# A change to a kernel

A Trainium2 kernel in raw Bass. Each change is traced through the code before it is run; then its result is given, and at the end why.

## The inputs

From the reference program:

~~~python
D_MODEL = 1024
BATCH = 1
SEQ = 256
DEPTH = 2
DEC_BATCH = 1
DEC_SEQ = 32
PAST_LEN = 512
CHUNK = 64
N_A = DEPTH // 2
N_B = DEPTH - N_A
HEAD_DIM = 64
N_HEADS = D_MODEL // HEAD_DIM
DECAY_LORA = 64
AAA_LORA = 64
GATE_LORA = 128
N_GROUPS = 4
EXP_PER_GROUP = 4
N_EXPERTS = N_GROUPS * EXP_PER_GROUP
EXP_HIDDEN = 256
TOP_K_INNER = 2
Q_BLOCK = 128
FORGET_BIAS = 2.0
ALPHA = (2.0 * DEPTH) ** 0.25
BETA = (8.0 * DEPTH) ** -0.25
LN_EPS = 1e-5
GN_EPS = 64e-5
F32 = jnp.float32
kernel_name = 'yoco_rwkv7_fox_hmoe_step'
~~~

The reference program's inputs, by name, type and shape:

~~~text
x_prompt: float32 [1, 256, 1024]
x_sample: float32 [1, 32, 1024]
state_shift: float32 [1, 1, 1024]
state_wkv: float32 [1, 1, 16, 64, 64]
cache_k: float32 [1, 512, 16, 64]
cache_v: float32 [1, 512, 16, 64]
cache_logf: float32 [1, 512, 16]
c_prompt: float32 [1, 1024]
c_sample: float32 [1, 1024]
ada_w: float32 [2, 1024, 6144]
ada_b: float32 [2, 6144]
ln_g: float32 [2, 2, 1024]
ln_b: float32 [2, 2, 1024]
a_mu: float32 [1, 6, 1024]
a_w_rkv: float32 [1, 3, 1024, 1024]
a_w0: float32 [1, 1024]
a_w1: float32 [1, 1024, 64]
a_w2: float32 [1, 64, 1024]
a_a0: float32 [1, 1024]
a_a1: float32 [1, 1024, 64]
a_a2: float32 [1, 64, 1024]
a_g1: float32 [1, 1024, 128]
a_g2: float32 [1, 128, 1024]
a_k_k: float32 [1, 1024]
a_k_a: float32 [1, 1024]
a_r_k: float32 [1, 16, 64]
a_lnx_g: float32 [1, 1024]
a_lnx_b: float32 [1, 1024]
a_w_o: float32 [1, 1024, 1024]
kv_w: float32 [1024, 2048]
f_w: float32 [1024, 16]
f_b: float32 [16]
b_wq: float32 [1, 1024, 1024]
b_wo: float32 [1, 1024, 1024]
rg_w: float32 [2, 1024, 4]
rg_b: float32 [2, 4]
re_w: float32 [2, 1024, 16]
re_b: float32 [2, 16]
exp_wg: float32 [2, 16, 1024, 256]
exp_wu: float32 [2, 16, 1024, 256]
exp_wd: float32 [2, 16, 256, 1024]
~~~

## The kernel

This version passes the check below. Parts that the changes do not touch are left out, as marked.

~~~python
from contextlib import ExitStack
import concourse.bass as bass
import numpy as np
from concourse import mybir
F32 = mybir.dt.float32
I32 = mybir.dt.int32
ALU = mybir.AluOpType
ACT = mybir.ActivationFunctionType
AX = mybir.AxisListType.X
P = 128
D, KT = 1024, 8
TP, TS = 256, 32
T = TP + TS
NTT = 3
TOK = (128, 128, 32)
# ... lines 16 to 18 left out
NG, EPG, NE = 4, 4, 16
FH = 256
C = 64
TROWS = 384
JMAX = 8
# ... lines 24 to 29 stand in the diff
ACOL = KT * T
GC = 2 * T
NGRP = 4
WCOL = KT * 512
ECOL = KT * 512 + 2 * D
NSLOT = 4
ADA_SLOTS = 24
ADA_TURN = 4
ADA_TURNS = ADA_SLOTS // ADA_TURN
# ... lines 39 to 41 left out
VEC = {n: i * KT for i, n in enumerate(
# ... lines 43 to 57 left out
class Chain:
    def __init__(self, eng, sem):
        self.eng, self.sem, self.base, self.k, self.turn, self.per = eng, sem, 0, 0, None, 0
    def did(self, ins):
        self.k += 1
        return ins.then_inc(self.sem, 1)
    def settle(self):
        at = self.base + self.k
        self.eng.wait_ge(self.sem, at if self.turn is None else self.turn * self.per + at)
    def link(self, ins):
        self.did(ins)
        self.settle()
    def until(self, mark):
        self.eng.wait_ge(self.sem, self.base + mark)
# ... lines 72 to 106 left out
        self.at = {}
# ... lines 108 to 124 left out
    before, last = {}, {}
    for job, b0 in BANK.items():
        banks = range(b0, b0 + (2 if job[:-1] == "KR" else 1))
        before[job] = sorted({last[b] for b in banks if b in last})
# ... lines 129 to 163 left out
    before, last = {}, {}
    for job, b0 in ABANK.items():
        banks = range(b0, b0 + (2 if job[:-1] in ("S", "SS", "ST") else 1))
        before[job] = sorted({last[b] for b in banks if b in last})
# ... lines 168 to 171 left out
def build(nc, I, O):
    ctx = ExitStack()
    with ctx:
# ... lines 175 to 188 left out
        TBL = sb("TBL", [P, NE * 4], I32)
        IDXJ = [sb(f"IDXJ{b}", [P, 4], I32) for b in range(2)]
        JI = [sb(f"JI{i}", [1, 28], I32) for i in range(2)]
# ... lines 192 to 198 left out
        arena = sb("arena", [P, ARENA])
        ps = ctx.enter_context(nc.psum_tensor("ps", [P, 8, 512], F32))
# ... lines 201 to 204 left out
        def cut(a, n):
            assert a + n <= ARENA, (a, n, ARENA)
            return arena[:, a:a + n]
        def act_flat(i):
            return cut(i * ACOL, ACOL)
        def acts(i):
            return act_flat(i).rearrange("p (k t) -> p k t", k=KT)
# ... lines 212 to 214 left out
        def co(name, rows=P, cols=P):
            return con[0:rows, CONST[name]:CONST[name] + cols]
        ident, ones = co("ident"), co("ones")
# ... lines 218 to 233 left out
        zsum_, ssum, lnm2 = (lnw[:, i * T:(i + 1) * T] for i in range(3))
        lnmu, lnr = zsum_, ssum
# ... lines 236 to 242 left out
        at = [10 * ACOL]
        def take(n):
            at[0] += n
            return cut(at[0] - n, n)
# ... lines 247 to 270 left out
        def wkv_tokens(i):
            return (TP, TS) if i == 0 else ((i - 1) * C, C)
# ... lines 273 to 276 left out
        at = [7 * ACOL]
        vt = take(2 * D).rearrange("p (j d) -> p j d", j=2)
        vtS = take(D)
        Pp = [[take(384) for _ in range(2)] for _ in range(2)]
        PT = [[take(384) for _ in range(2)] for _ in range(2)]
        Ps, PsT, PsT5 = ([take(n) for _ in range(2)] for n in (NKEY, 512, 128))
        CK, CV = ([take(1024) for _ in range(2)] for _ in range(2))
        sm = take(32)
        nF = take(T)
        nFS = take(NKEY)
        clf, lfo = take(PAST), take(T)
        lft = [take(T) for _ in range(3)]
        assert at[0] <= 14 * ACOL
        fw = cut(2 * ACOL + 6 * D, KT * 80)
        A_Q, A_KO, A_VO, A_O = 4, 3, 5, 1
        er = [cut(ARENA - 512 - (s + 1) * ECOL, ECOL) for s in range(NSLOT)]
        assert ARENA - 512 - NSLOT * ECOL >= 6 * ACOL and ARENA - 512 - ECOL >= 14 * ACOL
        ewgu = [e[:, 0:WCOL].rearrange("p (k n) -> p k n", k=KT) for e in er]
        ewd = [e[:, WCOL:ECOL].rearrange("p (f n) -> p f n", f=2) for e in er]
        at = [2 * ACOL]
        SEL = [take(NTT * 4 * C) for _ in range(2)]
        htok = take(3 * D).rearrange("p (i d) -> p i d", i=3)
        at = [2 * ACOL]
        zin = take(6 * D).rearrange("p (i r d) -> p i r d", i=3, r=2)
        at = [5 * ACOL]
        RT = take(16 * NTT * 16).rearrange("p (a b) -> p a b", a=16)
        JT = take(8 * JMAX * 16).rearrange("p (a b) -> p a b", a=8)
        LG = take(NTT * 20).rearrange("p (i n) -> p i n", i=NTT)
        lgf = take(T)[0:20]
        assert at[0] <= 6 * ACOL
        at = [2 * ACOL]
        xselT = [take(512) for _ in range(2)]
        ysel = [take(512) for _ in range(NSLOT)]
        yselJ = [take(512) for _ in range(2)]
        hsil, hid, hidT = ([take(P) for _ in range(2)] for _ in range(3))
        assert at[0] <= 5 * ACOL
        def ada_buf(turn, j):
            if turn == 0:
                return cut((6 * ACOL, 6 * ACOL + WCOL, 3 * ACOL, 11 * ACOL)[j], WCOL)
            if turn == 3:
                return er[0][:, 0:WCOL] if j == ADA_TURN - 1 else cut(ARENA - 512 - NSLOT * ECOL + j * WCOL, WCOL)
# ... lines 318 to 324 stand in the diff
            lora2_done lora2_act kk_sq norm_mm norm_root bc_mm kk_ready ka_ready decay_ready pre_ready prod_ready norm_inv bonus_mm bonus_done
# ... lines 326 to 332 stand in the diff
            o_ydve o_scat o_over z_in0 z_in1 zsum zt_mm zt_free
            fw_in attn_small f_mm f_act f_neg f_scan nf_ready kv_out logf_out g_in0 g_in1 att_mm att_dve att_act
            out_done o_free passed dve_ch act_ch pool_ch""".split()
# ... lines 336 to 339 left out
        def constant(eng):
            eng.sem_inc(s["passed"], 1)
        def further(eng, layer):
            n = eng.value_load(JI[layer][0:1, 24:25], min_val=0, max_val=JMAX // 2)
            before = eng.value_load(JI[0][0:1, 24:25], min_val=0, max_val=JMAX // 2) if layer else 0
            return n, before
        @block.sync
        def _(sp):
            sp.dma_start(vec[:], I["vecs"]).then_inc(s["consts_in"], 16)
            sp.dma_start(con[:], I["consts"]).then_inc(s["consts_in"], 16)
            sp.dma_start(small[:], I["small"]).then_inc(s["consts_in"], 16)
            sp.dma_start(act_flat(A_X), I["x"]).then_inc(s["x_in"], 16)
            def weights(slot, j):
                sp.dma_start(wslot[j].rearrange("p k n -> p (k n)"),
                             I["w"][bass.ds(slot, 1)].rearrange("a p n -> p (a n)")).then_inc(wready[j], 16)
# ... lines 355 to 357 left out
            def ada_weights(turn, j):
                sp.dma_start(ada_buf(turn, j), I["w"][turn * ADA_TURN + j]).then_inc(s[f"ada_in{j}"], 16)
# ... lines 360 to 363 left out
            sp.dma_start(lw, I["lora"]).then_inc(s["lora_in"], 16)
# ... lines 365 to 367 left out
            for turn in (1, 2):
                for j in range(ADA_TURN):
                    if turn > 1 or j:
                        sp.wait_ge(s["ada_done"], turn * ADA_TURN + j)
                    ada_weights(turn, j)
            sp.wait_ge(s["ada_done"], 3 * ADA_TURN)
# ... lines 374 to 381 left out
            def gate_up_dma(e, layer):
                sp.dma_start(er[e % NSLOT][:, 0:WCOL], I["experts"][e + layer * NE][:, 0:WCOL])\
                    .then_inc(s[f"e_in{e % NSLOT}"], 16)
            def down_dma(e, layer):
                sp.dma_start(er[e % NSLOT][:, WCOL:ECOL], I["experts"][e + layer * NE][:, WCOL:ECOL])\
                    .then_inc(s[f"e_dn{e % NSLOT}"], 16)
            def moe_loads(layer):
                sp.dma_start(rw[:], I["rw"][layer]).then_inc(s["rw_in"], 16)
# ... lines 390 to 400 left out
                for e in range(NSLOT, NE):
                    sp.wait_ge(s["gu_mm"], layer * NE + e - NSLOT + 1)
                    gate_up_dma(e, layer)
                    sp.wait_ge(s["dn_mm"], layer * NE + e - NSLOT + 1)
# ... lines 405 to 407 left out
                with sp.If(np_ > 0):
                    with sp.Fori(0, np_) as j:
                        sp.wait_ge(s["o_dn"], (before + j) * 2 + AHEAD)
                        for b in range(2):
                            sp.wait_ge(s["dn_mm"], (layer + 1) * NE - NSLOT + 1 + b)
# ... lines 413 to 426 stand in the diff
            for piece in range(4 * ADA_TURN, ADA_SLOTS):
                if piece > 4 * ADA_TURN:
                    sp.wait_ge(s["ada_done"], piece)
                ada_weights(piece // ADA_TURN, piece % ADA_TURN)
            half(7, 0)
            sp.wait_ge(s["ada_done"], ADA_SLOTS)
            moe_loads(1)
            sp.wait_ge(s["x_ready"], 4 * KT)
# ... lines 435 to 442 left out
        def _(pe):
            mm = nc.tensor.matmul
# ... lines 445 to 463 left out
            def ada_slot(turn, j):
                pe.wait_ge(s[f"ada_in{j}"], 16 * (turn + 1))
                if turn in (2, 4, 5) and j == 0:
                    pe.wait_ge(s["mod_ready"], turn * ADA_TURN)
                if turn == 4 and j == 0:
                    pe.wait_ge(s["f_neg"], 1)
                buf = ada_buf(turn, j)
                w = buf.rearrange("p (k q n) -> p k q n", k=2, q=4)
                for k in range(2):
                    for q in range(4):
                        last = mm(ps[32 * q:32 * q + 32, ADA_BANK[turn], :], c2[:, 2 * j + k, :], w[:, k, q, :],
                                  start=j == 0 and k == 0, stop=j == ADA_TURN - 1 and k == 1)
                last.then_inc(s["ada_done"], 1)
            def ada_columns(turn):
                pe.wait_ge(s["ada_rows"], turn + 1)
                if turn:
                    pe.wait_ge(s["mod_ready"], turn * ADA_TURN)
# ... lines 481 to 526 left out
            project(0, mixed(0), ready=lambda k: pe.wait_ge(s["mix_ready"], k + 1))
# ... lines 528 to 658 left out
            for k in range(KT):
# ... lines 660 to 662 left out
                mm(ps[:, k % 4, 0:T], co("bones"), acts(A_A)[:, k, :], start=True, stop=True)\
                    .then_inc(s["bonus_mm"], 1)
            pe.wait_ge(s["bonus_done"], KT)
            for k in range(KT):
                if k >= 4:
                    pe.wait_ge(s["gn_cent"], k - 3)
                mm(ps[:, k % 4, 0:T], co("bmean"), acts(A_Y)[:, k, :], start=True, stop=True)\
# ... lines 670 to 672 left out
            for k in range(KT):
                if k >= 4:
                    pe.wait_ge(s["gn_rstd"], k - 3)
                mm(ps[:, k % 4, 0:T], co("bmean"), acts(A_A)[:, k, :], start=True, stop=True)\
# ... lines 677 to 692 stand in the diff
                for k in range(KT):
                    pe.wait_ge(s["h_ready"], H0 + 2 * KT * layer + k + 1)
                    pe.wait_ge(s["hs_ready"], KT * layer + k + 1)
                    last = mm(ps[0:20, 0, 0:T], r[:, k, :], Hh[:, k, :], start=k == 0, stop=k == KT - 1)
                last.then_inc(s["lg_mm"], 1)
                pe.wait_ge(s["lg_act"], layer + 1)
                for i, n in enumerate(TOK):
                    last = tr(ps[0:n, 1, i * 20:(i + 1) * 20], lgf[:, i * P:i * P + n], 20)
                last.then_inc(s["lg_t"], 1)
                for i, n in enumerate(TOK):
# ... lines 703 to 708 left out
                mask = RT[:, 8, :].rearrange("p (i e) -> p i e", i=3)
                for i, n in enumerate(TOK):
                    o = ps[:, 0, i * 16:(i + 1) * 16]
                    for i2 in range(i):
                        mm(o, ones, mask[:, i2, :], start=i2 == 0, stop=False)
# ... lines 714 to 733 stand in the diff
                    return last
                def gate_up(slot, b):
                    for k in range(KT):
                        o = k % 4 * P + k // 4 * C
                        for j in range(2):
                            last = mm(ps[64 * j:64 * j + 64, 2 + b, 0:256], xselT[b][:, o:o + C],
# ... lines 740 to 743 left out
                def down(slot, b):
                    for f in range(2):
                        for n in range(2):
                            last = mm(ps[64 * n:64 * n + 64, 4 + b, :], hidT[b][:, f * C:(f + 1) * C],
# ... lines 748 to 750 left out
                def step_t(e):
                    pe.wait_ge(s[f"gath{e % NSLOT}"], 16 * (layer * NE // NSLOT + e // NSLOT + 1))
                    rows_in(xsel[e % NSLOT], e % 2).then_inc(s["xt_mm"], 1)
                def step_u(e):
                    pe.wait_ge(s[f"e_in{e % NSLOT}"], 16 * (layer * NE // NSLOT + e // NSLOT + 1))
                    pe.wait_ge(s["xt_act"], n0 + e + 1)
                    gate_up(e % NSLOT, e % 2).then_inc(s["gu_mm"], 1)
# ... lines 758 to 760 left out
                def step_d(e):
                    pe.wait_ge(s["ht2_ready"], n0 + e + 1)
                    pe.wait_ge(s[f"e_dn{e % NSLOT}"], 16 * (layer * NE // NSLOT + e // NSLOT + 1))
                    if n0 + e >= 2:
                        pe.wait_ge(s["y_dve"], n0 + e - 1 + AHEAD)
                    down(e % NSLOT, e % 2).then_inc(s["dn_mm"], 1)
                step_t(0)
                for e in range(NE):
# ... lines 769 to 774 stand in the diff
                step_d(NE - 1)
                pe.wait_ge(s["jobs_ready"], layer + 1)
                np_, base = further(pe, layer)
                with pe.If(np_ > 0):
                    with pe.Fori(0, np_) as j:
# ... lines 780 to 790 left out
                        pe.wait_ge(s["y_dve"], (layer + 1) * NE + AHEAD)
                        pe.wait_ge(s["o_ydve"], n * 2 + AHEAD)
                        for b in range(2):
# ... lines 794 to 802 stand in the diff
                        pe.wait_ge(s["zsum"], 2 * layer + k // 4 + 1)
                    if c >= 4:
                        pe.wait_ge(s["zt_free"], c - 3)
# ... lines 806 to 818 stand in the diff
            fwv = fw.rearrange("p (k n) -> p k n", k=KT)
            for k in range(KT):
                last = mm(ps[0:80, 7, 0:T], fwv[:, k, :], X[:, k, :], start=k == 0, stop=k == KT - 1)
# ... lines 822 to 824 left out
            Q, Kf, Vf = acts(A_Q), acts(A_KO), acts(A_VO)
            n16 = (slice(0, 16), slice(64, 80))
            def attend(job):
# ... lines 828 to 831 left out
                if name[:3] == "ada":
                    ada_slot(t, int(name[3]))
# ... lines 834 to 935 left out
        def _(dve):
            V = nc.vector
            ch = Chain(dve, s["dve_ch"])
            did, settle, link = ch.did, ch.settle, ch.link
# ... lines 940 to 972 left out
            dve.wait_ge(s["mod_ready"], ADA_TURN)
# ... lines 974 to 976 left out
            dve.sem_inc(s["mod_go"], 1)
# ... lines 978 to 1007 left out
            dve.sem_inc(s["decay_ready"], 1)
# ... lines 1009 to 1021 left out
            for k in range(KT):
# ... lines 1023 to 1025 left out
                dve.sem_inc(s["kk_ready"], 1)
                did(V.tensor_tensor(B[:, k, :], KK[:, k, :], A[:, k, :], ALU.mult))
            settle()
            dve.sem_inc(s["pre_ready"], 1)
            def chunk_mask(name):
                return bc(con[:, CHUNK[name]:CHUNK[name] + 64], 1, [P, KT, 64])
            def wkv(job):
                name, i = job[:-1], int(job[-1])
                if name == "mod":
                    parts(i)
                    if i == 2:
                        dve.wait_ge(s["mod_ready"], 3 * ADA_TURN)
# ... lines 1038 to 1055 left out
                elif name in ("D", "E16", "E32"):
                    made("L")
                    out, mask = {"D": ("Da", "d16"), "E16": ("E16", "e16"), "E32": ("E32", "e32")}[name]
# ... lines 1059 to 1080 left out
                elif name in ("KQ", "RK"):
# ... lines 1082 to 1084 left out
                    a, mask = {"KQ": (0, "up64"), "RK": (1, "upi64")}[name]
# ... lines 1086 to 1111 left out
            dve.sem_inc(s["prod_ready"], 1)
            for k in range(KT):
# ... lines 1114 to 1116 left out
                dve.sem_inc(s["bonus_done"], 1)
                did(V.tensor_scalar(K[:, k, :], K[:, k, :], v("lnx_b", k), None, ALU.add))
            for k in range(KT):
# ... lines 1120 to 1122 left out
                dve.sem_inc(s["gn_cent"], 1)
            mark = {}
            for i in range(KT + 2):
                for step, k in enumerate((i, i - 1, i - 2)):
# ... lines 1127 to 1131 left out
                    elif step == 1:
                        ch.until(mark[0, k])
                        did(V.scalar_tensor_tensor(Y[:, k, :], Y[:, k, :], v("lnx_g", k), K[:, k, :],
                                                   ALU.mult, ALU.add))
                    else:
                        ch.until(mark[1, k])
# ... lines 1138 to 1156 stand in the diff
                                                   Z[:, k, a:b], ALU.mult, ALU.add))
                    settle()
                    dve.sem_inc(freed, 1)
# ... lines 1160 to 1165 stand in the diff
                dve.wait_ge(s["ln_mu"], n + 1)
                dve.wait_ge(s["ln_sq"], KT * (n + 1))
                for k in range(2):
                    center(k)
                dve.wait_ge(s["ln_m2"], n + 1)
                dve.wait_ge(s["ln_var"], n + 1)
                link(V.scalar_tensor_tensor(lnr, ps[:, 5, 0:T], LN_EPS, lnm2, ALU.add, ALU.subtract))
# ... lines 1173 to 1190 stand in the diff
                did(V.tensor_copy(L3[0:TS, 2, :], ps[0:TS, 1, 40:60]))
                settle()
                gl = L3[:, :, 0:NG]
                def row(i, n):
                    return RT[:, i, 0:NTT * n].rearrange("p (i n) -> p i n", i=NTT)
                def col(i, j):
                    return RT[:, i, NTT * j:NTT * (j + 1)]
                def b3(x, n):
                    return bc(x, 2, [P, NTT, n])
                def first_max(vals, n, mx, eq, out, cn, vm):
                    link(V.tensor_reduce(mx, vals, AX, ALU.max))
                    link(V.tensor_tensor(eq, vals, b3(mx, n), ALU.is_equal))
                    link(V.tensor_tensor(eq, eq, bc(cn, 1, [P, NTT, n]), ALU.mult))
# ... lines 1204 to 1208 left out
                mask, posE, pr = row(8, NE), row(9, NE), row(10, NE)
                first_max(gl, NG, gmax, eq4, gsel, c4, vm)
                link(V.tensor_tensor(ex, gl, b3(gmax, NG), ALU.subtract))
                dve.sem_inc(s["rt_exp_in"], 1)
# ... lines 1213 to 1222 left out
                dve.sem_inc(s["rt_exp_in"], 1)
                link(V.tensor_tensor(mask, oh1, oh2, ALU.add))
                dve.sem_inc(s["mask_ready"], 1)
# ... lines 1226 to 1240 left out
                link(V.scalar_tensor_tensor(place, ps[:, 0, 0:48].rearrange("p (i e) -> p i e", i=NTT), 1.0, mask,
                                            ALU.add, ALU.mult))
                def select(g):
                    if 4 * layer + g >= 2:
                        dve.wait_ge(s["sel_mm"], 4 * layer + g - 1)
                    n4 = [P, NTT, 4, C]
                    V.tensor_tensor(SEL[g % 2].rearrange("p (i e j) -> p i e j", i=NTT, e=4),
# ... lines 1248 to 1270 stand in the diff
                    dve.wait_ge(s["tbl_scat"], 96)
                for r, (oh, w) in enumerate(((oh1, w1), (oh2, w2_))):
                    link(V.tensor_tensor(pr, oh, posE, ALU.mult))
# ... lines 1274 to 1277 left out
                    settle()
                dve.sem_inc(s["ent_ready"], 1)
                cnt = JT[0:1, 7, 0:16]
                J = [JT[0:1, i, 0:16] for i in range(3)]
                link(V.tensor_scalar(J[0], cnt, float(C), None, ALU.is_gt))
                for n in range(2, 5):
                    link(V.scalar_tensor_tensor(J[0], cnt, float(n * C), J[0], ALU.is_gt, ALU.add))
# ... lines 1285 to 1306 left out
                dve.sem_inc(s["jobs_ready"], 1)
# ... lines 1308 to 1320 left out
                def step_d(e):
                    dve.wait_ge(s["dn_mm"], n0 + e + 1)
                    if n0 + e >= NSLOT:
                        dve.wait_ge(s[f"z_scat{e % NSLOT}"], 16 * ((n0 + e) // NSLOT))
                    weighted(e % 2, ysel[e % NSLOT], TBL[:, 4 * e + 2:4 * e + 3]).then_inc(s["y_dve"], 1)
                for e in range(NE):
                    step_u(e)
# ... lines 1328 to 1333 stand in the diff
                    with dve.Fori(0, np_) as j:
                        n = base + j
                        for b in range(2):
# ... lines 1337 to 1346 left out
                for h in range(2):
                    c = slice(h * 512, (h + 1) * 512)
                    dve.wait_ge(s[f"z_in{h}"], 48 * (layer + 1))
# ... lines 1350 to 1352 left out
                    dve.sem_inc(s["zsum"], 1)
# ... lines 1354 to 1359 left out
            dve.wait_ge(s["mod_ready"], 4 * ADA_TURN)
            one_more((1, 1))
            dve.sem_inc(s["mod_go"], 1)
            dve.wait_ge(s["f_mm"], 1)
            link(V.tensor_scalar(lft[0][0:80, :], ps[0:80, 7, 0:T], small[0:80, 0:1], None, ALU.add))
            dve.sem_inc(s["f_neg"], 1)
            dve.wait_ge(s["f_act"], 1)
            link(V.scalar_tensor_tensor(lfo[0:80, :], lft[0][0:80, :], 0.0, lft[1][0:80, :], ALU.min, ALU.subtract))
            dve.sem_inc(s["f_scan"], 1)
# ... lines 1369 to 1380 left out
            dve.sem_inc(s["nf_ready"], 1)
# ... lines 1382 to 1438 left out
        def _(act):
            Ac = nc.scalar.activation
            ch = Chain(act, s["act_ch"])
            did, settle, link = ch.did, ch.settle, ch.link
            act.wait_ge(s["consts_in"], 48)
            Ac(csig[:], vec[:, VEC_C:VEC_C + 2 * KT], ACT.Sigmoid).then_inc(s["csig_done"], 1)
            def rows_of(turn):
                if turn:
                    act.wait_ge(s["ada_t"], turn + AHEAD)
                act.wait_ge(s["ada_done"], (turn + 1) * ADA_TURN)
# ... lines 1449 to 1543 left out
            def layer_norm(n):
                Z, layer = acts(ZB[n]), n // 2
                for k in range(KT):
                    act.wait_ge(s["z_ready"], KT * n + k + 1)
                    Ac(acts(SQB[n])[:, k, :], Z[:, k, :], ACT.Square).then_inc(s["ln_sq"], 1)
                act.wait_ge(s["ln_mean"], n + 1)
                Ac(lnmu, ps[:, 4, 0:T], ACT.Copy).then_inc(s["ln_mu"], 1)
                act.wait_ge(s["ln_mu"], n + 1)
                Ac(lnm2, lnmu, ACT.Square).then_inc(s["ln_m2"], 1)
                act.wait_ge(s["ln_inv"], n + 1)
                Ac(lnr, lnr, ACT.Sqrt).then_inc(s["ln_rstd"], 1)
                for k in range(KT):
                    act.wait_ge(s["u_ready"], KT * n + k + 1)
                    if n % 2:
                        Ac(X[:, k, :], Z[:, k, :], ACT.Identity, scale=v(f"g{layer}1", k), bias=v(f"b{layer}1", k))\
                            .then_inc(s["x_ready"], 1)
# ... lines 1560 to 1562 left out
            def moe(layer):
# ... lines 1564 to 1578 left out
                Ac(RT[:, 15, 21:24], RT[:, 15, 18:21], ACT.Exp).then_inc(s["rt_exp_out"], 1)
# ... lines 1580 to 1608 left out
                for i in range(NSLOT):
                    act.wait_ge(s[f"z_scat{i}"], 16 * (n0 + NE) // NSLOT)
                zr = zbuf[layer].rearrange("(r t h) d -> t r h d", r=2, h=2)
                for h in range(2):
                    for i, n in enumerate(TOK):
                        act.dma_start(zin[0:n, i, :, h * 512:(h + 1) * 512], zr[i * P:i * P + n, :, h, :])\
                            .then_inc(s[f"z_in{h}"], 16)
# ... lines 1616 to 1625 left out
            act.wait_ge(s["x_ready"], 2 * KT)
# ... lines 1627 to 1632 left out
            Ac(lft[1][0:80, :], lft[1][0:80, :], ACT.Ln, bias=ones[0:80, 0:1]).then_inc(s["f_act"], 1)
# ... lines 1634 to 1699 left out
        def _(pool):
            Pl = nc.gpsimd
            for n in ONE_AHEAD:
                pool.sem_inc(s[n], AHEAD)
            Pl.dma_start(ENT[:], I["ent"]).then_inc(s["tbl_fill"], 16)
            for layer in range(2):
                Pl.dma_start(tbl[layer], I["tbl0"]).then_inc(s["tbl_fill"], 16)
# ... lines 1707 to 1712 left out
            def wkv(job):
# ... lines 1714 to 1721 left out
                elif name == "rx":
                    pool.wait_ge(s["wkv_act"], ACT_TURN.after(i, "e3"))
                    ins = Pl.tensor_tensor(B["rx"][:, :, 0:n], acts(A_R)[:, :, t0:t0 + n], B["rx"][:, :, 0:n], ALU.mult)
                else:
                    pool.wait_ge(s["wkv_dve"], DVE_TURN.after(i, "D"))
                    ins = Pl.tensor_tensor(B["X"], B["Da"], bc64(con[:, CHUNK["id64"]:CHUNK["id64"] + 64]), ALU.add)
# ... lines 1728 to 1731 left out
            Pl.dma_start(stS.rearrange("p k n -> p (k n)"), I["state"]).then_inc(s["st_in"], 16)
            for job in WKV_POOL:
                wkv(job)
            for n, i in (("swkv", 0), ("pwkv", 4)):
                pool.wait_ge(s["wkv_dve"], DVE_TURN.after(i, "S"))
                Pl.dma_start(O[n], state_out(i).rearrange("p k n -> p (k n)")).then_inc(s["st_out"], 16)
# ... lines 1738 to 1747 stand in the diff
                    pool.wait_ge(s["u_ready"], KT * n + k + 1)
                    Pl.tensor_scalar(Hh[:, k, TP:T], Z[:, k, TP:T], folded(layer, 0, k, 1), folded(layer, 1, k, 1),
                                     ALU.mult, ALU.add).then_inc(s["hs_ready"], 1)
                for k in range(KT):
                    Pl.tensor_scalar(X[:, k, :], Z[:, k, :], v(f"g{layer}0", k), v(f"b{layer}0", k), ALU.mult, ALU.add)\
                        .then_inc(s["x_ready"], 1)
            def moe(layer):
                def places():
                    pool.wait_ge(s["tbl_fill"], 48)
                    pool.wait_ge(s["ent_ready"], layer + 1)
                    for r in range(2):
                        for i, n in enumerate(TOK):
                            Pl.indirect_dma_start(out=tbl[layer],
# ... lines 1761 to 1765 left out
                def gather(x, idx, done):
                    Pl.indirect_dma_start(out=x, out_offset=None, in_=hbuf[layer],
                                          in_offset=bass.IndirectOffsetOnAxis(ap=idx, axis=0),
                                          bounds_check=2 * T - 1, oob_is_err=False).then_inc(done, 16)
                def scatter(y, idx, done):
                    Pl.indirect_dma_start(out=zbuf[layer],
                                          out_offset=bass.IndirectOffsetOnAxis(ap=idx, axis=0),
                                          in_=y, in_offset=None,
                                          bounds_check=4 * T - 1, oob_is_err=False).then_inc(done, 16)
                n0 = layer * NE
                def fetch(e):
                    if e >= NSLOT:
                        pool.wait_ge(s["xt_mm"], n0 + e - NSLOT + 1)
                    gather(xsel[e % NSLOT], TBL[:, 4 * e:4 * e + 1], s[f"gath{e % NSLOT}"])
                def send(e):
                    pool.wait_ge(s["y_dve"], n0 + e + 1 + AHEAD)
                    scatter(ysel[e % NSLOT], TBL[:, 4 * e + 1:4 * e + 2], s[f"z_scat{e % NSLOT}"])
                def fetch_jobs(j, n):
                    for b in range(2):
                        row = pool.value_load(JI[layer][0:1, bass.ds(j * 2 + (12 + b), 1)], min_val=0,
                                              max_val=NE * TROWS - C)
                        for h in range(2):
                            Pl.dma_start(IDXJ[b][64 * h:64 * h + 64], tbl[layer][bass.ds(row, C), 4 * h:4 * h + 4])\
                                .then_inc(s["oidx"], 16)
                    pool.wait_ge(s["oidx"], n * 64 + 64 * (layer + 1))
                    constant(pool)
# ... lines 1792 to 1804 stand in the diff
                    if e == 2:
                        pool.wait_ge(s["tbl_scat"], 96 * (layer + 1))
                        pool.wait_ge(s["jobs_ready"], layer + 1)
# ... lines 1808 to 1813 stand in the diff
                    with pool.Fori(0, np_) as j:
                        n = base + j
                        for b in range(2):
# ... lines 1817 to 1820 left out
                        pool.sem_inc(s["o_free"], 1)
                        fetch_jobs(j + 1, n + 1)
                for b in range(2):
                    pool.wait_ge(s[f"o_gath{b}"], (np_ + base) * 16 + 16 * (layer + 1))
                    pool.sem_inc(s["o_over"], 1)
            layer_norm(0)
            moe(0)
            layer_norm(1)
            pool.wait_ge(s["x_ready"], 2 * KT)
            Pl.dma_start(clf[0:16, :], I["clf"]).then_inc(s["attn_small"], 16)
            for g in range(NGRP):
                if g >= 2:
                    pool.wait_ge(s["att_mm"], APE_TURN.after(g - 2, "SO"))
                for dst, src in ((CK, "ck"), (CV, "cv")):
                    Pl.dma_start(dst[g % 2], I[src][g]).then_inc(s[f"g_in{g % 2}"], 16)
# ... lines 1836 to 1838 left out
def kernel(x_prompt, x_sample, state_shift, state_wkv, cache_k, cache_v, cache_logf, c_prompt,
# ... lines 1840 to 1935 left out
    arrays, I = {}, {}
    for n, a in A.items():
# ... lines 1938 to 1941 left out
        I[n] = nc.dram_tensor("in_" + n, a.shape, mybir.dt.from_np(a.dtype), kind="ExternalInput").ap()
# ... lines 1943 to 1957 left out
~~~

## The check

Each version is built for the chip and then run in the instruction-level simulator with its race detector on. The run must end, and the outputs must be finite and agree with the reference within bounds. A version can fail by a data race, a semaphore race, a deadlock, NaN or inf, wrong values, a read of memory that it has not written, or a refusal by the build. The simulator fills memory that was never written with NaN and refuses most reads of bytes that still belong to an earlier tile. The race detector takes semaphore waits and drains, with what follows from them, as order. Queue order serves between TensorE's matmuls and transposes, except in the row-tile case below; on another engine it does not order a compute instruction's write after an earlier compute instruction's read, whatever the distance. It also counts as data races, when nothing orders them, two engines on one PSUM bank and 32-partition quadrant, reads included; two matmuls from different row tiles of one tiling mode into one bank and quadrant; and two Pool instructions in which different Q7 cores both read or both write the same 16 partitions, the cores being counted from each operand's start partition. A wait on an engine's compute instruction covers its earlier compute instructions. Most reads of SBUF or PSUM bytes last written under another tensor's name are refused, padding included.

## Change 1, to the kernel above

~~~diff
--- before.py
+++ after.py
@@ -24,6 +24,7 @@
 NO_ROW = 4000
 BIG = 1e30
 AHEAD = 1
+OWN = 5
 ALPHA = 4.0 ** 0.25
 DECAY = float(np.exp(-0.5))
 LN_EPS, GN_EPS = 1e-5, 64e-5
@@ -318,7 +319,7 @@
             return ring[:, 0:WCOL] if turn < 3 else er[0][:, 0:WCOL]
         xsel = [ring[:, WCOL + n * 512:WCOL + (n + 1) * 512] for n in range(NSLOT)]
         xselJ = [ring[:, WCOL + n * 512:WCOL + (n + 1) * 512] for n in range(NSLOT, NSLOT + 2)]
-        ZB, SQB = (4, 5, 4, 5), (5, 1, 5, 1)
+        ZB, SQB = (4, 5, 4, 5), (3, 1, 3, 1)
         names = """consts_in x_in lora_in rw_in wready0 wready1
             ada_in0 ada_in1 ada_in2 ada_in3 mod_go xx_edge ada_done ada_rows ada_t csil_ready
             csig_done mod_ready h_ready mix_ready tile_done tile_free shift_out lora1_done lora1_act
@@ -326,7 +327,7 @@
             st_in st_out
             wkv_mm wkv_dve wkv_act wkv_pool
             gn_mean gn_cent gn_sq gn_var gn_rstd yo_ready
-            z_ready ln_sum ln_ssum ln_sq ln_mean ln_mu ln_m2 ln_var ln_inv ln_rstd u_ready x_ready hs_ready
+            z_ready ln_sum ln_ssum ln_cent ln_sq ln_mean ln_mu ln_m2 ln_var ln_inv ln_rstd u_ready x_ready hs_ready
             lg_mm lg_act lg_t ht_mm ht_evac hbuf_out rt_exp_in rt_exp_out mask_ready pos_mm
             jobs_ready ent_ready tbl_fill tbl_scat sel_ready sel_mm tbl_ready cnt_mm e_in0 e_in1 e_in2 e_in3 e_dn0 e_dn1 e_dn2 e_dn3 gath0 gath1 gath2 gath3 xt_mm gu_mm silu_done
             xt_act hid_ready ht2_mm ht2_ready dn_mm y_dve z_scat0 z_scat1 z_scat2 z_scat3 o_in0 o_in1 oidx o_gath0 o_gath1 o_xt_mm o_xta o_gu o_silu o_hid o_ht_mm o_ht o_dn
@@ -413,14 +414,13 @@
                             ej = sp.value_load(JI[layer][0:1, bass.ds(j * 2 + b, 1)], min_val=0, max_val=NE - 1)
                             expert_dma(b, ej, layer, s[f"o_in{b}"])
             moe_loads(0)
+            for h in range(2):
+                sp.wait_ge(s[f"z_in{h}"], 48)
             half(4, 0)
-            sp.wait_ge(s["dn_mm"], NE)
-            for j in range(ADA_TURN - 1):
-                ada_weights(3, j)
-            sp.wait_ge(s["zsum"], 2)
             sp.wait_ge(s["o_over"], 2)
             half(4, 1)
-            ada_weights(3, ADA_TURN - 1)
+            for j in range(ADA_TURN):
+                ada_weights(3, j)
             for n in range(10, 14):
                 half(n // 2, n % 2)
             sp.wait_ge(s["tile_done"], 48)
@@ -677,16 +677,20 @@
                     .then_inc(s["gn_var"], 1)
             project(3, lambda k: acts(A_KK)[:, k, :], ready=lambda k: pe.wait_ge(s["yo_ready"], k + 1))
             def layer_norm(n):
+                if n % 2:
+                    add_squares(n, KT - 2)
                 pe.wait_ge(s["ln_sum"], n + 1)
                 mm(ps[:, 4, 0:T], co("mean"), zsum_, start=True, stop=False)
                 pe.wait_ge(s["z_ready"], KT * (n + 1))
                 mm(ps[:, 4, 0:T], co("mean"), acts(ZB[n])[:, KT - 1, :], start=False, stop=True)\
                     .then_inc(s["ln_mean"], 1)
-                pe.wait_ge(s["ln_ssum"], n + 1)
-                mm(ps[:, 5, 0:T], co("mean"), ssum, start=True, stop=False)
-                pe.wait_ge(s["ln_sq"], KT * (n + 1))
-                mm(ps[:, 5, 0:T], co("mean"), acts(SQB[n])[:, KT - 1, :], start=False, stop=True)\
-                    .then_inc(s["ln_var"], 1)
+                if not n % 2:
+                    pe.wait_ge(s["ln_ssum"], n // 2 + 1)
+                    mm(ps[:, 5, 0:T], co("mean"), ssum, start=True, stop=False)
+                add_squares(n, KT - 1).then_inc(s["ln_var"], 1)
+            def add_squares(n, k):
+                pe.wait_ge(s["ln_sq"], KT * n + k + 1)
+                return mm(ps[:, 5, 0:T], co("mean"), acts(SQB[n])[:, k, :], start=k == 0, stop=k == KT - 1)
             def moe(layer):
                 pe.wait_ge(s["rw_in"], 16 * (layer + 1))
                 r = rw[:].rearrange("p (k n) -> p k n", k=KT)
@@ -714,20 +718,22 @@
                     last = mm(o, co("up")[0:n, :], mask[0:n, i, :], start=i == 0, stop=True)
                 last.then_inc(s["pos_mm"], 1)
                 pe.wait_ge(s["ht_evac"], 6 * (layer + 1))
-                for i, n in enumerate(TOK):
-                    last = mm(ps[:, 6, 448:464], ones[0:n, :], mask[0:n, i, :], start=i == 0, stop=i == 2)
-                last.then_inc(s["cnt_mm"], 1)
                 val = VAL[:].rearrange("p (i e c) -> p i e c", i=NTT, e=NE)
-                for g in range(4):
+                def tables(g):
                     pe.wait_ge(s["sel_ready"], 4 * layer + g + 1)
                     sel = SEL[g % 2].rearrange("p (i e j) -> p i e j", i=NTT, e=4)
                     for e4 in range(4):
                         e = 4 * g + e4
                         for i, n in enumerate(TOK):
                             for r in HALF:
-                                last = mm(ps[r, 6 if g == 0 else 7, 4 * e:4 * e + 3], sel[0:n, i, e4, :],
+                                last = mm(ps[r, 6 + g % 2, 4 * e:4 * e + 3], sel[0:n, i, e4, :],
                                           val[0:n, i, e, :], start=i == 0, stop=i == 2)
                     last.then_inc(s["sel_mm"], 1)
+                tables(0)
+                for i, n in enumerate(TOK):
+                    last = mm(ps[:, 7, 448:464], ones[0:n, :], mask[0:n, i, :], start=i == 0, stop=i == 2)
+                last.then_inc(s["cnt_mm"], 1)
+                tables(1)
                 def rows_in(x, b):
                     for q in range(4):
                         last = tr(ps[:, b, q * P:(q + 1) * P], x[:, q * P:(q + 1) * P], P)
@@ -769,6 +775,8 @@
                     if e + 1 < NE:
                         step_t(e + 1)
                     step_u(e)
+                    if e < 2:
+                        tables(2 + e)
                     if e:
                         step_d(e - 1)
                     step_h(e)
@@ -794,9 +802,6 @@
                             pe.wait_ge(s["o_ht"], n * 2 + b + 1)
                             down(b, b).then_inc(s["o_dn"], 1)
                     pe.wait_ge(s["o_ydve"], (np_ + base) * 2 + AHEAD)
-                if layer == 0:
-                    for j in range(ADA_TURN - 1):
-                        ada_slot(3, j)
                 for k in range(KT):
                     c = layer * KT + k
                     if k % 4 == 0:
@@ -806,13 +811,15 @@
                     for i, n in enumerate(TOK):
                         last = tr(ps[:, k % 4, i * P:i * P + n], zin[0:n, i, 0, k * P:(k + 1) * P], n)
                     last.then_inc(s["zt_mm"], 1)
+                    if k > 1:
+                        add_squares(2 * layer + 1, k - 2)
             layer_norm(0)
             moe(0)
             layer_norm(1)
             def last_of_turn(tile):
-                if tile == 2:
-                    ada_slot(3, ADA_TURN - 1)
-                if tile == 3:
+                if tile < ADA_TURN:
+                    ada_slot(3, tile)
+                if tile == 4:
                     ada_columns(3)
             project(4, lambda k: X[:, k, :], ready=lambda k: pe.wait_ge(s["x_ready"], KT + k + 1), then=last_of_turn)
             pe.wait_ge(s["fw_in"], 16)
@@ -1138,19 +1145,19 @@
                         V.tensor_tensor(KK[:, k, :], Y[:, k, :], G[:, k, :], ALU.mult).then_inc(s["yo_ready"], 1)
                     mark[step, k] = ch.k
             def scaled_x(n):
+                if n:
+                    dve.wait_ge(s["x_ready"], KT * n)
                 link(V.tensor_scalar(act_flat(ZB[n]), act_flat(A_X), ALPHA, None, ALU.mult))
             def residual(n, layer, comp, tiles, freed, first):
                 Z = acts(ZB[n])
                 if not n % 2:
                     scaled_x(n)
                 for k in range(KT):
-                    if k == 2:
-                        did(V.tensor_tensor(zsum_, Z[:, 0, :], Z[:, 1, :], ALU.add))
-                    elif k > 2:
-                        did(V.tensor_tensor(zsum_, zsum_, Z[:, k - 1, :], ALU.add))
-                    if k == KT - 1:
-                        settle()
-                        dve.sem_inc(s["ln_sum"], 1)
+                    if k > 1 and not n % 2:
+                        did(V.tensor_tensor(zsum_, Z[:, 0, :] if k == 2 else zsum_, Z[:, k - 1, :], ALU.add))
+                        if k == KT - 1:
+                            settle()
+                            dve.sem_inc(s["ln_sum"], 1)
                     dve.wait_ge(tiles, first + k + 1)
                     for st, (a, b) in enumerate(STREAMS):
                         did(V.scalar_tensor_tensor(Z[:, k, a:b], ps[:, k % 4, a:b], m(layer, comp, k, st),
@@ -1160,6 +1167,10 @@
                     dve.sem_inc(s["z_ready"], 1)
             def layer_norm(n):
                 Z, cent = acts(ZB[n]), []
+                if not n % 2:
+                    dve.wait_ge(s["ln_sq"], KT * n + 1)
+                    for x in (LG, RT, JI[n // 2][:]):
+                        did(V.memset(x, 0))
                 def center(k):
                     did(V.tensor_tensor(Z[:, k, :], Z[:, k, :], lnmu, ALU.subtract))
                     cent.append(ch.k)
@@ -1173,18 +1184,17 @@
                 link(V.tensor_scalar(lnr, lnr, LN_EPS, None, ALU.max))
                 V.reciprocal(lnr, lnr).then_inc(s["ln_inv"], 1)
                 for k in range(KT):
-                    if k + 2 < KT:
+                    if k + 2 < OWN:
                         center(k + 2)
-                    ch.until(cent[k])
                     if k == 0:
                         dve.wait_ge(s["ln_rstd"], n + 1)
+                    if k < OWN:
+                        ch.until(cent[k])
+                    else:
+                        dve.wait_ge(s["ln_cent"], (KT - OWN) * n + k - OWN + 1)
                     V.tensor_tensor(Z[:, k, :], Z[:, k, :], lnr, ALU.mult).then_inc(s["u_ready"], 1)
-                dve.wait_ge(s["x_ready"], KT * (n + 1))
             def moe(layer):
                 L3 = LG
-                did(V.memset(LG, 0.0))
-                did(V.memset(RT, 0.0))
-                did(V.memset(JI[layer][:], 0))
                 settle()
                 dve.wait_ge(s["lg_t"], layer + 1)
                 did(V.tensor_copy(L3[:, 0:2, :], ps[:, 1, 0:40].rearrange("p (i n) -> p i n", i=2)))
@@ -1248,23 +1258,23 @@
                                     place[:, :, 4 * g:4 * g + 4].unsqueeze(3).to_broadcast(n4),
                                     slots1.unsqueeze(1).unsqueeze(1).to_broadcast(n4), ALU.is_equal)\
                         .then_inc(s["sel_ready"], 1)
-                def table(g, a, b):
-                    dve.wait_ge(s["sel_mm"], 4 * layer + g)
-                    t4, p4 = (x.rearrange("p (e c) -> p e c", c=4)[:, a:b, :]
-                              for x in (TBL[:], ps[:, 6 if a == 0 else 7, 0:64]))
+                def table(g):
+                    dve.wait_ge(s["sel_mm"], 4 * layer + g + 1)
+                    t4, p4 = (x.rearrange("p (e c) -> p e c", c=4)[:, 4 * g:4 * g + 4, :]
+                              for x in (TBL[:], ps[:, 6 + g % 2, 0:64]))
                     did(V.tensor_scalar(t4[:, :, 0:2], p4[:, :, 0:2], norow, None, ALU.add))
                     did(V.tensor_copy(t4[:, :, 2].bitcast(F32), p4[:, :, 2]))
                     settle()
                     dve.sem_inc(s["tbl_ready"], 1)
                 select(0)
                 select(1)
-                table(1, 0, 4)
+                table(0)
                 select(2)
+                table(1)
                 select(3)
                 link(V.tensor_tensor(posE, place, bc(cE, 1, [P, NTT, NE]), ALU.add))
-                table(4, 4, NE)
                 dve.wait_ge(s["cnt_mm"], layer + 1)
-                did(V.tensor_copy(JT[0:1, 7, 0:16], ps[0:1, 6, 448:464]))
+                did(V.tensor_copy(JT[0:1, 7, 0:16], ps[0:1, 7, 448:464]))
                 settle()
                 ent = ENT[:].rearrange("p (i r w) -> p i r w", i=3, r=2)
                 if layer:
@@ -1328,6 +1338,8 @@
                     if e:
                         step_d(e - 1)
                     step_h(e)
+                    if e < 2:
+                        table(2 + e)
                 step_d(NE - 1)
                 np_, base = further(dve, layer)
                 with dve.If(np_ > 0):
@@ -1738,10 +1750,15 @@
             ch = Chain(pool, s["pool_ch"])
             def layer_norm(n):
                 Z, Q, layer = acts(ZB[n]), acts(SQB[n]), n // 2
+                total, x, ready, done = (zsum_, Z, "z_ready", "ln_sum") if n % 2 else (ssum, Q, "ln_sq", "ln_ssum")
                 for k in range(1, KT - 1):
-                    pool.wait_ge(s["ln_sq"], KT * n + k + 1)
-                    ch.link(Pl.tensor_tensor(ssum, Q[:, 0, :] if k == 1 else ssum, Q[:, k, :], ALU.add))
-                pool.sem_inc(s["ln_ssum"], 1)
+                    pool.wait_ge(s[ready], KT * n + k + 1)
+                    ch.link(Pl.tensor_tensor(total, x[:, 0, :] if k == 1 else total, x[:, k, :], ALU.add))
+                pool.sem_inc(s[done], 1)
+                pool.wait_ge(s["ln_mu"], n + 1)
+                pool.wait_ge(s["ln_sq"], KT * (n + 1))
+                for k in range(OWN, KT):
+                    Pl.tensor_tensor(Z[:, k, :], Z[:, k, :], lnmu, ALU.subtract).then_inc(s["ln_cent"], 1)
                 if n % 2:
                     return
                 for k in range(KT):
@@ -1792,13 +1809,13 @@
                     for b in range(2):
                         gather(xselJ[b], IDXJ[b][:, 0:1], s[f"o_gath{b}"])
                 pool.wait_ge(s["hbuf_out"], 48 * (layer + 1))
-                pool.wait_ge(s["tbl_ready"], 2 * layer + 1)
+                pool.wait_ge(s["tbl_ready"], 4 * layer + 1)
                 for e in range(NSLOT):
                     fetch(e)
                 places()
                 if layer == 0:
                     Pl.dma_start(fw, I["fw"]).then_inc(s["fw_in"], 16)
-                pool.wait_ge(s["tbl_ready"], 2 * layer + 2)
+                pool.wait_ge(s["tbl_ready"], 4 * layer + 2)
                 for e in range(NSLOT, NSLOT + 2):
                     fetch(e)
                 for e in range(NE):
@@ -1808,6 +1825,8 @@
                         np_, base = further(pool, layer)
                         fetch_jobs(0, base)
                     if e + NSLOT + 2 < NE:
+                        if (e + NSLOT + 2) % 4 == 0:
+                            pool.wait_ge(s["tbl_ready"], 4 * layer + (e + NSLOT + 2) // 4 + 1)
                         fetch(e + NSLOT + 2)
                     send(e)
                 with pool.If(np_ > 0):
~~~

### Trace

1. Hunks in order.
- OWN=5.
- SQB becomes (3,1,3,1).
- New semaphore `ln_cent`.
- SP: waits on `z_in0/1` ≥48 before `half(4,0)`. The `dn_mm` and `zsum` waits go, and all four turn-3 ada loads follow `o_over`.
- PE `layer_norm`: for odd n the squares are summed in bank 5 by `add_squares`.
- PE tables: `tables(g)` uses bank 6+g%2, the count moves to bank 7 columns 448:464, and tables 2 and 3 move into expert trips 0 and 1.
- PE: `ada_slot(3,·)` moves into project(4), and `add_squares` enters the zin transpose loop.
- DVE: `scaled_x` waits on `x_ready`, `zsum_` only for even n, memsets of LG/RT/JI moved into the norm, centering split, final `x_ready` wait removed, `table(g)` per group, tables 2 and 3 after step_h(0) and step_h(1).
- Pool: sums `zsum_` for odd n, centers k=5..7, and uses `tbl_ready` counts of 4 per layer.

2. `ln_cent`: Pool gives 3 increments per norm. DVE waits for `(KT - OWN) * n + k - OWN + 1`. For n=0, k=5 that is 1 and k=7 is 3; for n=1, k=5 it is 4. The counts match. Pool reads `lnmu` after `ln_mu` ≥ n+1, and after `ln_sq` ≥ 8(n+1), so ACT has read Z before it is centered.

3. Does Pool's n=1 write of `zsum_` race with n=0 reads of `lnmu`, the same bytes? Pool waits for `z_ready` ≥10. DVE raises that after having waited for `ln_cent` 3 and for its own centers. Ordered.

4. `ln_sum` is now raised by DVE (n even) and Pool (n odd). Each round follows the previous one, Pool's through `z_ready` and DVE's at n=2 through `ln_cent`, so wait n+1 can be met only by its own increment. `ln_ssum` is waited for at n//2+1: 1, then 2, matching two Pool increments.

5. `x_ready`: Pool gives 8 at n=0, ACT 8 at n=1. ACT's n=1 increments follow `u_ready` of DVE, which has passed `scaled_x(1)` with `x_ready` ≥8. No mixed increments there.

6. What else did the removed wait order? `fw = cut(2 * ACOL + 6 * D, KT * 80)`: ACOL=8·288=2304, so fw is 10752..11392, inside slot 4 (9216..11520), over Z k=5..7 of norm 0. Pool reads those for X. Pool then starts `Pl.dma_start(fw, ...)` after `ent_ready`. Formerly DVE's `x_ready` ≥8 preceded `ent_ready`. On the printed lines nothing now makes the DMA wait for those X reads; `hs_ready` covers only the earlier Hh instructions. Whether a Pool DMA is ordered after its queue's earlier compute is not settled by the Trainium skill. A possible race, kept open.

7. Squares in slot 3 for n=0: the slot numbers of the RWKV tensors, A_KK among them, are left out. For n=2 slot 3 is A_KO, whose matmul reads come before the output projection that z depends on.

8. PSUM banks for tables. tables(0) is in bank 6; the count and then tables(1) are in bank 7. tables(2) writes bank 6 after `sel_ready` 3, and DVE issues select(2) only after table(0) has settled. tables(3) writes bank 7 at trip e=1. DVE's count copy from bank 7 comes after select(3), so is it ordered? PE's step_h(0) comes before tables(3), and by its name it waits for `hid_ready`, which DVE gives after the count copy. Its lines are left out, as is the bank of the hid transposes. Not decided against.

9. SBUF side of the moved tables. Layout lines, all printed:
`at = [2 * ACOL]`, `SEL = [take(NTT * 4 * C) for _ in range(2)]`: base 4608, size 3·4·64=768. SEL[0] is 4608..5376, SEL[1] 5376..6144.
Later `at = [2 * ACOL]`, `xselT = [take(512) for _ in range(2)]`: xselT[0] is 4608..5120, xselT[1] 5120..5632; ysel[0] begins at 5632.
So xselT lies over SEL. Before the change all four SEL reads preceded `step_t(0)` on PE, and `xt_mm` carried that order to the writer of xselT.

10. Run the new order, layer 0. PE: tables(0), count, tables(1), step_t(0) (waits gath0 ≥16). In trip e=0: step_t(1), step_u(0), then `tables(2 + e)` = tables(2). step_u(0) has `pe.wait_ge(s["xt_act"], n0 + e + 1)` = 1, so xselT[0] has been filled before tables(2) reads SEL[0], which shares 4608..5120. Could the evacuator hold back until tables(2) is done? No: step_u(0) needs `xt_act` and stands ahead of tables(2), so that would deadlock instead.

11. Is DVE's select(2) write to SEL[0] ordered against the xselT[0] write? select(2) waits for `sel_mm` ≥1 and follows table(0) with its `tbl_ready` increment. The gather needs `tbl_ready` ≥1 and `hbuf_out` 48, then gath0, step_t(0), `xt_mm`, the evacuation. Neither chain contains the other: select(2) comes after the increment that released the gather. Two unordered writes to 4608..5120.

12. Likewise xselT[1] (5120..5632) is filled after step_t(1), which PE issued just ahead of tables(2). That matmul reads SEL[0] up to 5376, with no wait between that covers this fill. Even a lucky schedule leaves activations where one-hot selectors should be, or selectors inside the xselT operand.

13. Remaining places. SP's new waits: `z_in` is raised by ACT after all `z_scat`, and does not need half(4,0), so no cycle shows. Bank 5 in the zin loop: `zsum` ≥1 stands before k=0, and DVE gives it after its reads of banks 4 and 5. Tile 3's ada_slot precedes ada_columns at tile 4; ACT's place for rows_of(3) is left out. Pool's table waits: e+6=8 waits for 3 and 12 waits for 4, raised by DVE trips 0 and 1. Those precede the sends needed, so no cycle.

14. Weighing: the SEL/xselT overlap holds on every schedule and is met in the first layer, in expert trips 0 and 1. The fw DMA is an additional, uncertain race. Wrong values would follow from the same overlap, but the detector should report the unordered SBUF accesses first. Forecast: a data race between the selector writes or reads and the evacuation into xselT.

Verdict before the run: it fails with a data race (chance of passing: 5 in 100).

### Result

The version failed with a data race.

~~~text
RaceCondition: Single-core race (core 0)
WRITE(arena) without proper synchronization with prior op WRITE(arena) which is DVE instruction #360, but this WRITE is only synchronized with DVE instructions through #359.
Prior Instruction I-6499 : DVE TensorTensor wait:S[sel_mm]>=1 out=[dt.float32@arena_set+4608:[[39168, 128], [1, 768]]] in=[dt.float32@arena_set+12056:[[39168, 128], [16, 3], [1, 4], [0, 64]], dt.float32@con_set+2880:[[2948, 128], [0, 3], [0, 4], [1, 64]]] op=AluOpType.is_equal  update:S[sel_ready]++1
Current Instruction I-7963 : ACT Activation wait:S[xt_mm]>=1 out=[dt.float32@arena_set+4608:[[39168, 128], [1, 512]]] in=[dt.float32@ps_set:[[4096, 128], [1, 512]], 0, 1, 0] func=ActivationFunctionType.Copy  update:S[xt_act]++1
~~~

## Trying a fix

Steps 9 to 11 found this: prior I-6499 is `select(2)` writing `SEL[0]`, 768 floats from 4608; current I-7963 evacuates `xselT[0]`, 512 floats there. DVE's #360 lacks an edge. The buffers need separate bytes; step 6's unguarded `fw` load is the sibling.

~~~diff
--- before.py
+++ after.py
@@ -307,8 +307,8 @@
         assert at[0] <= 6 * ACOL
         at = [2 * ACOL]
-        xselT = [take(512) for _ in range(2)]
         ysel = [take(512) for _ in range(NSLOT)]
         yselJ = [take(512) for _ in range(2)]
         hsil, hid, hidT = ([take(P) for _ in range(2)] for _ in range(3))
+        xselT = [take(512) for _ in range(2)]
         assert at[0] <= 5 * ACOL
         def ada_buf(turn, j):
@@ -1811,4 +1811,5 @@
                 pool.wait_ge(s["hbuf_out"], 48 * (layer + 1))
                 pool.wait_ge(s["tbl_ready"], 4 * layer + 1)
+                pool.wait_ge(s["x_ready"], KT * (2 * layer + 1))
                 for e in range(NSLOT):
                     fetch(e)
~~~

`xselT` moves to 8448..9472, clear of `SEL`. `ysel` now covers 4608..6656, but its first write waits for a down projection issued after `tables(3)`. The total stays 9472. The `x_ready` counts 8 and 24 order Pool's Z reads before the gathers, hence `xselT`, and before `fw`. The main risk is a hidden PSUM race: the banks of the hidden transposes and ACT's order around `ada_slot(3, ...)` are left out. Chance of passing: 77 in 100.

The patched version failed with a data race.

~~~text
RaceCondition: Single-core race (core 0)
WRITE(arena) without proper synchronization with prior op WRITE(arena) that updates ada_in2 to 64, but this WRITE only waited on ada_in2 >= 48. Both are SDMA packets (numbered per (queue, engine) ring, over the whole run, in the order their producers registered them): prior is packets on HWDGE queue of SP (qSPDynamicHW) engines 0,1,2,3,4,5,6,7,8,9,10,11,12,13,14,15 (#64 on engine 0); current is packets on SWDGE queue 0 (qPoolDynamic) engines 0,1,2,3,4,5,6,7,8,9,10,11,12,13,14,15 (#60 on engine 0): different DMA queues, and nothing but a waited semaphore orders packets across queues. Remedy: wa [cut]
[cut]
~~~

### A second try, on top of the first

The first fault is gone and another now shows. The prior is SP's turn-3 load of piece 2, `ada_in2` to 64, into `ada_buf(3, 2)`: 14080 + 2·4096 = 22272 to 26368. The current write comes from Pool's queue, likely `CK`: `take` from 16128 gives 22272 after `PT`, and with NKEY likely 544, `CK[0]` begins at 24640. Formerly `ada_slot(3, 2)` preceded the zin transposes, so Pool's `x_ready` wait covered it. The change moved it into `project(4)`. Pool must wait until that slot has been read: `ada_done` 12 + 3 = 15. That covers load and matmuls, where `ada_in2` would cover only the load. Pieces 0 and 1 lie under `vt` to `PT`, likely written after the projections; piece 3 starts at 32512, past the attention's 32256.

~~~diff
--- before.py
+++ after.py
@@ -1848,4 +1848,5 @@
             layer_norm(1)
             pool.wait_ge(s["x_ready"], 2 * KT)
+            pool.wait_ge(s["ada_done"], 4 * ADA_TURN - 1)
             Pl.dma_start(clf[0:16, :], I["clf"]).then_inc(s["attn_small"], 16)
             for g in range(NGRP):
~~~

Count 15 is reached only after PE has waited for `ada_in2` at 64 and read the piece, so both cache loads come later. Tiles 0 to 2 of `project(4)` need X and the weights, nothing Pool loads afterwards, so no cycle shows. The doubts lie in left-out lines: ACT's place for the turn-3 rows, whose last `ada_slot` now comes one tile later, and the bank `ADA_BANK[3]`. They weigh less than the ordering gained. Chance of passing: 80 in 100.

The patched version passed the check.

The run confirms the two patches together, though the patched version was not run on a chip. Both are cures: selectors and `xselT` have separate bytes, and the cache loads wait for piece 2's reads. No run tested the `x_ready` wait alone. NKEY, and so `CK[0]` at 24640, was guessed from left-out lines. With that guess `clf` lies past 26368, and the added wait holds its load without need.

## Why change 1 failed

The rule comes from the first message: outside TensorE's own pairs of matmuls and transposes, a later write to shared bytes must be synchronized with the earlier write, directly or through something that is ordered after that write. An order on the instruction before it, even on the same engine, does not serve.

Before the change this overlay was protected because PE finished all four table groups, and so waited for every `sel_ready`, before `step_t(0)`.

The second run gives the rule for the weights: two DMAs on different queues are ordered only through a waited semaphore. A buffer's next load must follow both its last load and its last reader. Before the change, PE read the first three turn-3 pieces ahead of the zin transposes. The residual, the norm and `x_ready` carried that to Pool. With those matmuls inside `project(4)`, `x_ready` no longer implies them.

A chip would likely be harmed (not run): by the code the buffers share bytes while both are in use, so selectors or activations can be overwritten, and likely turn-3 weights by the cache loads.

The trace in hindsight. The forecast was right. Step 11 decided it and names the reported pair exactly; step 9's addresses recount correctly.

Step 6 says the order "is not settled by the Trainium skill". The PSUM page says a sequencer waits only for earlier instructions to be dispatched, and the GPSIMD page says completion gates only what waits on the semaphore. On the printed lines no wait or drain put the `fw` write at 10752..11392 over Z k=5..7 after Pool's X reads; no run reported it. In the patched version Pool's `x_ready` wait stands ahead of that DMA.

The trace missed the second fault. Steps 1 and 13 note that `ada_slot(3, ...)` moved into `project(4)`, but neither compares `ada_buf(3, 2)` with the attention buffers that Pool loads after `x_ready`.

Steps 7, 8 and 13 rest partly on left-out lines, as does "every schedule" in step 14, which needs step_h. The patched version's pass settles step 8's bank 7 doubt for the simulator only.

To carry over. When work is moved later, past the step that used to separate two overlaid buffers, compute both address ranges. Check that the second buffer's first write waits for the last write and read of the first, not merely for an earlier instruction of the same engine. Do this for each piece of work that the change moves, the weight buffers included.
